# A change to a kernel

A Trainium2 kernel in raw Bass. Each change is traced through the code before it is run; then its result is given, and at the end why.

## The inputs

From the reference program:

~~~python
D_MODEL = 2048
BATCH = 1
SEQ = 256
DEPTH = 1
HEAD_DIM = 128
D_MIX = D_MODEL
GLA_HEADS = D_MIX // 2 // HEAD_DIM
GLA_DK = HEAD_DIM // 2
GLA_DV = HEAD_DIM
GLA_RANK = 16
GLA_TAU = 16.0
GLA_CHUNK = 64
FOX_HEADS = D_MIX // 4 // HEAD_DIM
FOX_BLOCK = 128
MEM_HEADS = 4
MEM_TOKENS = 256
N_OUT_HEADS = GLA_HEADS + FOX_HEADS + MEM_HEADS
D_FF = 4 * D_MODEL
EPS = 1e-6
N_MIXERS = 2
N_A_LAYERS = (DEPTH + N_MIXERS - 1) // N_MIXERS
N_B_LAYERS = DEPTH // N_MIXERS
HGRN_EXPAND = 128
HGRN_HEADS = D_MODEL // HGRN_EXPAND
HGRN_KEY_DIM = HGRN_HEADS * HGRN_EXPAND
HGRN_HEAD_V = D_MODEL // HGRN_HEADS
CHUNK = 64
CONV_WIDTH = 3
FFN_DIM = 5632
_drawn_inputs = setup_inputs
def setup_inputs(seed=0):
    out = dict(first_inputs(seed))
    for name, value in second_inputs(seed + 1).items():
        if name != "x":
            out[name + "_2"] = value
    return out
def setup_inputs(seed=0):
    import zlib
    import numpy as np
    out = dict(_drawn_inputs(seed))
    spreads = {}
    factors = {'fox_q_norm_g': 8.0,
     'fox_k_norm_g': 8.0,
     'mem_norm_g': 6.067,
     'mem_q_norm_g': 8.0,
     'mem_k_norm_g': 8.0,
     'out_norm_g': 4.189,
     'hgrn_gnorm_2': 141.343,
     'norm_pre_mix_2': 15.488,
     'norm_post_mix_2': 29.932,
     'norm_pre_ffn_2': 4.294,
     'norm_post_ffn_2': 77.729,
     'mlp_norm_g': 3.337}
    for name, (base, spread) in spreads.items():
        noise = np.random.default_rng([zlib.crc32(name.encode()), seed]).standard_normal(out[name].shape)
        drawn = base * np.exp(spread * noise) if base else spread * noise
        out[name] = __import__('jax').numpy.asarray(drawn.astype(out[name].dtype))
    for name, factor in factors.items():
        out[name] = (out[name] * factor).astype(out[name].dtype)
    return out
~~~

## The kernel

This version passes the check below. Parts that the changes do not touch are left out, as marked.

~~~python
from contextlib import ExitStack
import numpy as np
import concourse.bass as bass
from concourse import mybir
F32 = mybir.dt.float32
F32R = mybir.dt.float32r
BF16 = mybir.dt.bfloat16
U8 = mybir.dt.uint8
ALU = mybir.AluOpType
ACT = mybir.ActivationFunctionType
AX = mybir.AxisListType
P = 128
T = 256
TT = T // P
D = 2048
KC = D // P
COLS = 512
WIN = 2
RAW_SLOTS = 6
AHEAD = 5
DFF = 4 * D
FF_BLOCKS = DFF // D
FFN = 5632
FFN_BLOCKS = FFN // COLS
HEADS4 = 4
GROUPS = D // COLS
LEVELS = 7
EPS = 1e-6
HEAD_DIM = 128
GLA_DK = 64
GLA_TAU = 16.0
NEG = -1e30
GQ, GK, GV, GG, GA, FQ, FK, FV, FG, FF, MQ, MG = (
    0, 512, 1024, 2048, 3072, 3088, 3600, 4112, 4624, 5136, 5140, 5652)
VEC = {}
# ... lines 36 to 41 left out
VECS = _at
MEM_SET, X_SET, MLP_SET, PREMIX_SET, PREFFN_SET = range(5)
O_EVENT = {2: 1, 3: 2, 0: 3, 1: 4}
class Job:
    def __init__(self, kind, act, weight, rows, col, needs, buf, start, offset=0):
        self.kind, self.act, self.weight, self.rows, self.col = kind, act, weight, tuple(rows), col
        self.needs, self.buf, self.start, self.offset = needs, buf, start, offset
        self.windows = len(self.rows) // WIN
        self.end = start + self.windows - 1
    def chunk(self, i):
        return self.rows[i] - self.offset
class Plan:
    def __init__(self):
        self.jobs, self.early, self.late, self.windows = [], {}, {}, 0
    def job(self, kind, act, weight, col, rows=range(KC), needs=None, offset=0):
        j = Job(kind, act, weight, rows, col, needs, len(self.jobs) % 2, self.windows, offset)
        self.jobs.append(j)
        self.windows += j.windows
        return j
    def put(self, w, name, *args):
        self.late.setdefault(w, []).append((name, *args))
    def put_early(self, w, name, *args):
        self.early.setdefault(w, []).append((name, *args))
EVENTS = {
# ... lines 66 to 107 left out
    "f_sigmoid": dict(f_sigmoid=1),
    "f_make": dict(f_ready=1),
    "q_evict": dict(q_scaled=1),
    "q_sigmoid": dict(gate_sigmoid=1),
    "q_make": dict(hgrn_ready=1),
    "hgrn_diagonal": dict(scored=1, diagonal=1),
    "hgrn_level": dict(scored=1, stepped=1),
    "hgrn_across": dict(scored=1, across=1),
    "hgrn_attend": dict(attended=1),
    "m_part": dict(m_set=1),
    "m_join": dict(m_added=1),
    "m_square": dict(m_squared=1),
    "m_gain": dict(m_gained=1),
# ... lines 121 to 132 left out
KINDS = sorted({k for e in EVENTS.values() for k in e})
EMPTIES = {"copy_job": "copied", "sigmoid_gate": "sigmoid_gated", "silu_gate": "silu_gated",
# ... lines 135 to 170 left out
        elif name in ("fv", "gv0", "gv1"):
            p.put_early(j.end, "copy_job", j.buf, {"fv": "vf", "gv0": "gv0", "gv1": "gv1"}[name], "x")
        elif name in ("fg", "mg"):
            p.put_early(j.end, "sigmoid_gate", j.buf, name)
        elif name in ("gg0", "gg1"):
# ... lines 176 to 183 left out
        end = start + 2 * HEADS4
# ... lines 185 to 190 left out
    for level in range(LEVELS):
# ... lines 192 to 199 left out
def plan_out(p):
    late, whole = range(8, KC), list(range(8, KC)) + list(range(8))
    last = None
    for c, rows in ((1, late), (0, whole), (1, range(8)), (2, whole), (3, whole)):
        j = last = p.job("tokens", "B", "w_out", c * COLS, rows=rows, needs=("o_low", None))
        p.put_early(j.end, "add_to_h", j.buf, c)
        if rows is not late:
            plan_turn(p, j.end + 2, c, "mlp_g", "A")
    return last
def plan_turn(p, w, c, vector, to):
    p.put(w, "h_turn", vector, to, 2 * c)
    p.put(w, "h_turn", vector, to, 2 * c + 1)
    p.put(w, "h_square", c)
    if c == GROUPS - 1:
        p.put(w, "h_stat")
# ... lines 215 to 228 left out
def plan_hgrn(p):
    for g in range(GROUPS):
        needs = ("low_made", PREMIX_SET) if g == 0 else None
        base = p.windows
        for direction in (0, 1):
# ... lines 234 to 239 left out
            p.put(j.end + 1, "f_make", direction, g)
        j = p.job("features", "A", "hgrn_w_in", g * COLS)
        p.put_early(j.end, "q_evict", j.buf)
        p.put(j.end, "q_sigmoid")
        p.put(j.end + 1, "q_make")
        p.put(base + 26, "hgrn_diagonal")
        for i in range(2 * LEVELS):
            p.put(base + 27 + i * 12 // 14, "hgrn_level", i // 2, i % 2)
        j = p.job("tokens", "A", "hgrn_w_in", 3 * D + g * COLS)
        p.put_early(j.end, "copy_job", j.buf, "v", "h")
        j = p.job("tokens", "A", "hgrn_w_in", 4 * D + g * COLS)
        p.put(base + 39, "hgrn_across")
        p.put_early(j.end, "silu_gate", j.buf, "g")
        p.put(base + 41, "hgrn_attend")
# ... lines 254 to 272 left out
    end = p.windows - 1
# ... lines 274 to 284 left out
    def up(which, b):
        needs = ("low_made", PREFFN_SET) if b == 0 else None
        j = p.job("features", "A", "ffn_w_in", b * COLS + (FFN if which == "value" else 0), needs=needs)
        p.put_early(j.end, "z_evict", j.buf)
        p.put(j.end, "conv_mid", which, b)
        p.put(j.end + 1, "conv_side", which, b)
        if which == "gate":
            p.put(j.end + 2, "gate_sigmoid")
            p.put(j.end + 3, "gate_mul")
        else:
            p.put(j.end + 1, "y_mul")
            p.put(j.end + 2, "y_split", b)
# ... lines 297 to 319 left out
PLAN = Plan()
# ... lines 321 to 324 left out
HGRN_END = PLAN.windows
plan_hgrn_out(PLAN)
FFN_START = PLAN.windows
plan_ffn(PLAN)
WINDOW = [(j, k) for j in PLAN.jobs for k in range(j.windows)]
assert len(WINDOW) == PLAN.windows and max(max(PLAN.early), max(PLAN.late)) < PLAN.windows
class Counts:
    def __init__(self):
        self.n = {}
    def at(self, kind, ahead=0):
        return self.n.get(kind, 0) + ahead
    def add(self, name):
        for kind, by in EVENTS[name].items():
            self.n[kind] = self.n.get(kind, 0) + by
def walk(counts, window, split, stage):
    for w in range(-AHEAD, PLAN.windows):
        if w >= 0:
            window(w)
        for name, *args in PLAN.early.get(w, ()):
            stage(w, name, *args)
            counts.add(name)
        if w + AHEAD < PLAN.windows:
            split(w, w + AHEAD)
        for name, *args in PLAN.late.get(w, ()):
            stage(w, name, *args)
            counts.add(name)
def emptied():
    counts, held, at = Counts(), [[], []], {}
# ... lines 353 to 355 left out
    def stage(w, name, *args):
        if name in EMPTIES and args[0] is not None:
            buf = args[0]
            at[held[buf][seen[buf]]] = (EMPTIES[name], counts.at(EMPTIES[name], 1))
            seen[buf] += 1
# ... lines 361 to 363 left out
EMPTIED = emptied()
def build(nc, d, out):
    ctx = ExitStack()
    with ctx:
        def sb(name, shape, dt=F32):
            return ctx.enter_context(nc.sbuf_tensor(name, shape, dt))
        def sem(name):
            return ctx.enter_context(nc.semaphore(name))
# ... lines 372 to 376 left out
        H = sb("H", [P, TT, D])
        M = sb("M", [P, TT, D])
        slots = sb("slots", [P, 10, 1024])
        vec = sb("vec", [P, VECS])
        ident = sb("ident", [P, P])
        ones = sb("ones", [P, P])
        diag = sb("diag", [P, TT, P])
        R = sb("R", [P, T])
        ident16 = sb("ident16", [P, P], BF16)
        causal16 = sb("causal16", [P, TT, T], BF16)
        sibling = sb("sibling", [P, 2 * LEVELS, 64], U8)
        half = sb("half", [P, 8])
        sums = sb("sums", [P, 8])
        col_sums = sb("col_sums", [P, TT, GROUPS])
        msq = sb("msq", [P, 8])
        rstd = sb("rstd", [P, 8])
        rstd_in = {n: sb(f"rstd_{n}", [P, TT]) for n in ("mem", "x", "h")}
# ... lines 394 to 399 left out
        J = [ctx.enter_context(nc.psum_tensor(f"job{b}", [P, 2, COLS], F32)) for b in range(2)]
        att = ctx.enter_context(nc.psum_tensor("att", [P, 4, COLS], F32))
# ... lines 402 to 404 left out
        a_slot = lambda i: slots[:, i, :]
        a2 = lambda i: slots[:, i:i + 2, :].rearrange("p a n -> p (a n)")
        by_token = lambda ap: ap.rearrange("p (a b) -> p a b", a=2)
        by_feature = lambda ap: ap.rearrange("p (c t) -> p c t", t=T)
        job_features = lambda buf: J[buf][:, :, :].rearrange("p a (b t) -> p (a b) t", t=T)
        in_t = {"mem": by_feature(Mf), "x": by_feature(Hf)}
        in_squares = {"mem": (a_slot(2), a_slot(3)), "x": (a_slot(8), a_slot(9))}
        in_gain = {"mem": "mem_g", "x": "attn_g"}
        sibling_raw = slots[:, 7, 0:2 * LEVELS * 64].rearrange("p (l c) -> p l c", l=2 * LEVELS)
        causal_raw = slots[:, 6, 512:1024].rearrange("p (i j) -> p i j", i=TT)
        B1 = {"mkT": a_slot(0), "mv": a_slot(1), "qTf": a_slot(4), "kTf": a_slot(5), "vf": a_slot(6),
              "fg": a_slot(7), "qTm": a_slot(8), "mg": a_slot(9), "gv0": a_slot(0), "gv1": a_slot(1),
              "gg0": a_slot(2), "gg1": a_slot(3), "v": a_slot(4), "g": a_slot(5)}
        square, normed_heads = a_slot(2), a_slot(3)
        small_raw = a2(4)
# ... lines 420 to 425 left out
        probsT = m_slot(3)[:, 512:1024].rearrange("p (i j c) -> p i j c", i=TT, j=TT)
        gla = {"E": m_slot(0), "KS": m_slot(1), "QP": m_slot(2), "q": a_slot(7)}
        gla_diag = a2(4)
        gla_off = a_slot(6)
        gated = m_slot(3)
        junk = slots[:, 9, 0:COLS]
        hg = {"QP": [a_slot(0), a_slot(1)], "KS": [a_slot(2), a_slot(3)], "f": [a_slot(6), a_slot(7)],
              "q": a_slot(8), "diag": a_slot(9), "sig": m_slot(0), "kk": m_slot(1), "off": m_slot(1),
              "sq": m_slot(2)}
        post_g = a2(6)
        z_conv, y_gate, y_value, y_sig, y = a_slot(0), a_slot(1), a_slot(2), a_slot(3), a_slot(4)
        def V(name, i=0, n=1):
            at, size = VEC[name]
            return vec[:, at + i:at + i + n]
        def m_block(c, last):
            if last:
                return M[:, :, c * COLS:(c + 1) * COLS]
            return by_token(a_slot(c))
# ... lines 444 to 453 left out
        S = {k: sem(k) for k in KINDS}
        def wait(engine, counts, kind, ahead=1):
            value = counts.at(kind, ahead)
            if value > 0:
                engine.wait_ge(S[kind], value)
        def hview(ap, m):
            return ap.rearrange("p (n two m) -> p n two m", two=2, m=m)
        def o_first(who, g):
            return {"gla0": 0, "gla1": 4, "fox": 8, "mem": 12, "hgrn": 4 * (g or 0)}[who]
        def conv_w(which, b, x, tap):
            at = VEC["conv"][0] + tap + 3 * (x + 4 * b) + (FFN // P * 3 if which == "value" else 0)
            return vec[:, at:at + 1]
        block = ctx.enter_context(nc.Block())
        @block.sync
        def _(sp):
# ... lines 469 to 472 left out
            def load(w):
                if w >= RAW_SLOTS:
                    sp.wait_ge(low_ready, w - RAW_SLOTS + 1)
                sp.dma_start(raw[:, w % RAW_SLOTS, :, :], d["weights"][w]).then_inc(raw_loaded[w % RAW_SLOTS], 16)
            sp.dma_start(vec[:, 0:cut], d["vecs"][:, 0:cut]).then_inc(gains_loaded, 16)
            for w in range(4):
                first[w]()
                load(w)
            sp.dma_start(ident[:, :], d["ident"]).then_inc(const_loaded, 16)
            sp.dma_start(vec[:, cut:VECS], d["vecs"][:, cut:VECS]).then_inc(const_loaded, 16)
            load(4)
            load(5)
            sp.dma_start(sibling_raw, d["sibling"]).then_inc(const_loaded, 16)
            sp.dma_start(causal_raw, d["causal"]).then_inc(const_loaded, 16)
            for w in range(6, PLAN.windows):
                load(w)
# ... lines 489 to 492 left out
                elif w == 10:
                    sp.dma_start(small_raw, d["w_small"]).then_inc(small_loaded, 16)
                    sp.dma_start(w2, d["w2"]).then_inc(small_loaded, 16)
                elif w == 30:
                    sp.wait_ge(S["low_made"], KC)
                    sp.wait_ge(S["in_squared"], 2)
                    sp.dma_start(H[:, :, :], d["x"].rearrange("(t p) n -> p t n", p=P)).then_inc(h_loaded, 16)
                elif w == HGRN_END + 10:
                    sp.wait_ge(S["stepped"], LEVELS + 2 * LEVELS * GROUPS)
                    sp.dma_start(post_g, d["post_mix_g"].partition_broadcast(P)).then_inc(post_g_loaded, 16)
                elif w == FFN_START + 40:
                    sp.wait_ge(S["m_gained"], GROUPS)
                    sp.dma_start(post_g, d["post_ffn_g"].partition_broadcast(P)).then_inc(post_g_loaded, 16)
            for c in range(GROUPS):
                sp.wait_ge(out_ready, c + 1)
                cols = slice(c * COLS, (c + 1) * COLS)
                sp.dma_start(out.rearrange("(t p) n -> p t n", p=P)[:, :, cols], H[:, :, cols]).then_inc(stored, 16)
            sp.wait_ge(stored, 16 * GROUPS)
        @block.gpsimd
        def _(pool):
            n = Counts()
            steps = [0]
            def done(ins):
                steps[0] += 1
                ins.then_inc(pool_self, 1)
                pool.wait_ge(pool_self, steps[0])
# ... lines 519 to 521 left out
            def stage(w, name, *a):
                if name == "square_in":
                    acc, part = in_squares[a[0]]
                    for i in range(4):
                        pool.wait_ge(in_loaded[a[0]][i], 16)
                        piece = in_t[a[0]][:, 4 * i:4 * i + 4, :]
                        done(nc.gpsimd.tensor_tensor(by_feature(acc if i == 0 else part), piece, piece, ALU.mult))
                        if i > 0:
                            done(nc.gpsimd.tensor_tensor(acc, acc, part, ALU.add))
                    done(nc.gpsimd.tensor_tensor(acc[:, 0:512], acc[:, 0:512], acc[:, 512:1024], ALU.add))
                    nc.gpsimd.tensor_tensor(acc[:, 0:256], acc[:, 0:256], acc[:, 256:512], ALU.add)\
                        .then_inc(S["in_squared"], 1)
                elif name in ("stat_in", "h_stat"):
                    to, kind = (rstd_in[a[0]], "rstd_in") if name == "stat_in" else (rstd_in["h"], "rstd_h")
                    wait(pool, n, "mean_square")
                    if name == "h_stat":
                        wait(pool, n, "diag_made", 0)
                        wait(pool, n, "silu_gated", 0)
                        wait(pool, n, "h_added", 0)
                    nc.gpsimd.tensor_tensor(to[:, :], msq[:, 0:TT], half[:, 0:TT], ALU.pow).then_inc(S[kind], 1)
                elif name in ("head_norm", "o_norm", "post_stat"):
                    cols = TT if name == "post_stat" else 8
                    wait(pool, n, "mean_square")
                    wait(pool, n, "o_ready", 0)
                    wait(pool, n, "head_normed", 0)
                    nc.gpsimd.tensor_tensor(rstd[:, 0:cols], msq[:, 0:cols], half[:, 0:cols],
                                            ALU.pow).then_inc(S["rstd"], 1)
            walk(n, lambda w: None, lambda w, s: None, stage)
        @block.tensor
        def _(pe):
            n = Counts()
            waited = {}
            def once(kind, value):
                if value > waited.get(kind, 0):
                    waited[kind] = value
                    pe.wait_ge(S[kind], value)
# ... lines 558 to 595 left out
            def h_turn(vector, i):
                bank = i % 4
                if i == 0:
                    for kind in ("o_low", "head_out", "across", "rows_ready", "diagonal", "stepped", "attended"):
                        wait(pe, n, kind, 0)
                wait(pe, n, "h_added", 0)
                wait(pe, n, "low_made", -3)
                for c in range(2):
                    for t in range(TT):
                        mm = nc.tensor.transpose(att[:, bank, (2 * c + t) * P:(2 * c + t + 1) * P],
                                                 H[:, t, (2 * i + c) * P:(2 * i + c + 1) * P], ident[:, :])
                mm.then_inc(S["turned"], 1)
            def head_turn(src, event_in, event_out):
                pe.wait_ge(const_loaded, 64)
                wait(pe, n, event_in, 0)
                wait(pe, n, "head_out", 0)
                wait(pe, n, "o_low", 0)
                for h in range(HEADS4):
                    for t in range(TT):
                        at = h * T + t * P
                        mm = nc.tensor.transpose(att[:, 2 + at // COLS, at % COLS:at % COLS + P],
                                                 src[:, t * COLS + h * P:t * COLS + (h + 1) * P], ident[:, :])
                mm.then_inc(S[event_out], 1)
            def stat_in(who):
                pe.wait_ge(ones_set, 1)
                wait(pe, n, "in_squared", 0)
                wait(pe, n, "mean_square", 0)
                acc = in_squares[who][0]
                for t in range(TT):
                    mm = nc.tensor.matmul(att[:, 1, t * P:(t + 1) * P], acc[:, t * P:(t + 1) * P], ones[:, :],
                                          start=True, stop=True)
                mm.then_inc(S["in_summed"], 1)
            def rows():
                wait(pe, n, "diag_made", 0)
                for kind in ("low_made", "mean_square", "stepped", "across"):
                    wait(pe, n, kind, 0)
                nc.tensor.matmul(att[:, 1, 0:T], ones[:, :], diag[:, :, :].rearrange("p t c -> p (t c)"),
                                 start=True, stop=True).then_inc(S["rows_done"], 1)
            def small_product():
                wait(pe, n, "small_low", 0)
                wait(pe, n, "low_made", 0)
                for c in range(KC):
                    for wt, a in ((small_high, act_high["A"]), (small_high, act_low["A"]),
                                  (small_low, act_high["A"])):
                        mm = nc.tensor.matmul(att[:, 0, 0:T], wt[:, c * P:(c + 1) * P], a[:, c, :],
                                              start=c == 0 and a is act_high["A"] and wt is small_high,
                                              stop=c == KC - 1 and wt is small_low)
                mm.then_inc(S["small_done"], 1)
            def decay_product():
                pe.wait_ge(small_loaded, 32)
                wait(pe, n, "small_out", 0)
                wait(pe, n, "rows_ready", 0)
                for f in range(4):
                    mm = nc.tensor.matmul(att[:, f // 2, (f % 2) * T:(f % 2 + 1) * T], w2[:, f * P:(f + 1) * P],
                                          ga_sb[0:32, :], start=True, stop=True)
                mm.then_inc(S["decay_done"], 1)
# ... lines 652 to 668 left out
            def turn_probs(h):
                wait(pe, n, "probs", 0)
                wait(pe, n, "probs_t", 0)
                for i in range(TT):
                    for j in range(TT):
                        mm = nc.tensor.transpose(att[:, 1, (2 * i + j) * P:(2 * i + j + 1) * P],
                                                 probs[:, i, j * P:(j + 1) * P], ident[:, :])
                mm.then_inc(S["probs_turned"], 1)
# ... lines 677 to 689 left out
            def gla_head(x, head, tokens):
                at = (head // 2) * T
                lanes = slice(GLA_DK * (head % 2), GLA_DK * (head % 2) + GLA_DK)
                return x[lanes, at + tokens.start:at + tokens.stop]
            def gla_diagonal():
# ... lines 695 to 705 left out
                mm.then_inc(S["scored"], 1)
            def gla_level(level):
                m = 1 << level
                wait(pe, n, "diagonal", 0)
                wait(pe, n, "stepped", 0)
                for head in range(8):
                    for t in range(TT):
                        at = ((head // 2) * 2 + t) * 64
                        tok = slice(t * P, (t + 1) * P)
                        mm = nc.tensor.matmul(att[:, head % 2, at:at + 64], gla_head(gla["KS"], head, tok),
                                              hview(gla_head(gla["QP"], head, tok), m)[:, :, 1, :],
                                              start=True, stop=True)
                mm.then_inc(S["scored"], 1)
            def gla_across():
                wait(pe, n, "stepped", 0)
                for head in range(8):
                    at = (head // 2) * P
                    mm = nc.tensor.matmul(att[:, head % 2, at:at + P], gla_head(gla["KS"], head, slice(0, P)),
                                          gla_head(gla["QP"], head, slice(P, T)), start=True, stop=True)
                mm.then_inc(S["scored"], 1)
            def gla_attend(half_):
                wait(pe, n, "across", 0)
                wait(pe, n, "copied", 0)
                wait(pe, n, "stepped", 0)
                wait(pe, n, "o_low", 0)
                v = B1[f"gv{half_}"]
                for i in range(TT):
# ... lines 733 to 744 left out
            def hgrn_diagonal():
                wait(pe, n, "hgrn_ready", 0)
                wait(pe, n, "across", 0)
                wait(pe, n, "rows_ready", 0)
                for h in range(HEADS4):
                    for t in range(TT):
                        at = (2 * h + t) * P
                        tok = slice(h * T + t * P, h * T + (t + 1) * P)
                        mm = nc.tensor.matmul(att[:, at // COLS, at % COLS:at % COLS + P], hg["kk"][:, tok],
                                              hg["q"][:, tok], start=True, stop=True)
                mm.then_inc(S["scored"], 1)
            def hgrn_level(level, direction):
                m = 1 << level
                wait(pe, n, "diagonal", 0)
                wait(pe, n, "stepped", -1)
                for h in range(HEADS4):
                    for t in range(TT):
                        at = (2 * h + t) * 64
                        tok = slice(h * T + t * P, h * T + (t + 1) * P)
                        mm = nc.tensor.matmul(att[:, direction, at:at + 64], hg["KS"][direction][:, tok],
                                              hview(hg["QP"][direction][:, tok], m)[:, :, 1 - direction, :],
                                              start=True, stop=True)
                mm.then_inc(S["scored"], 1)
            def hgrn_across():
                wait(pe, n, "stepped", 0)
                for direction in (0, 1):
                    for h in range(HEADS4):
                        keys = slice(h * T + direction * P, h * T + (direction + 1) * P)
                        queries = slice(h * T + (1 - direction) * P, h * T + (2 - direction) * P)
                        mm = nc.tensor.matmul(att[:, direction, h * P:(h + 1) * P], hg["KS"][direction][:, keys],
                                              hg["QP"][direction][:, queries], start=True, stop=True)
                mm.then_inc(S["scored"], 1)
            def hgrn_attend():
                wait(pe, n, "across", 0)
                wait(pe, n, "copied", 0)
                wait(pe, n, "stepped", 0)
                wait(pe, n, "o_low", 0)
                v = B1["v"]
                for i in range(TT):
                    for h in range(HEADS4):
                        o = att[:, 2 + i, h * P:(h + 1) * P]
                        at = (2 * h + i) * P
                        nc.tensor.matmul(o, hg["diag"][:, at:at + P],
                                         v[:, i * COLS + h * P:i * COLS + (h + 1) * P], start=True, stop=False)
                        at, j = (1 - i) * COLS + h * P, 1 - i
                        mm = nc.tensor.matmul(o, hg["off"][:, at:at + P],
                                              v[:, j * COLS + h * P:j * COLS + (h + 1) * P],
                                              start=False, stop=True)
                mm.then_inc(S["attended"], 1)
            def stage(w, name, *args):
                if name == "h_turn":
                    h_turn(args[0], args[2])
                elif name == "rows":
                    rows()
                elif name == "head_turn":
                    head_turn(normed_heads, "head_normed", "head_turned")
                elif name == "o_turn":
                    head_turn(gated, "o_ready", "o_turned")
                elif name in ("stat_in", "small_product", "decay_product", "logits", "turn_probs", "attend",
                              "gla_diagonal", "gla_level", "gla_across", "gla_attend", "hgrn_diagonal",
                              "hgrn_level", "hgrn_across", "hgrn_attend"):
                    {"stat_in": stat_in, "small_product": small_product, "decay_product": decay_product,
                     "logits": logits, "turn_probs": turn_probs, "attend": attend,
                     "gla_diagonal": gla_diagonal, "gla_level": gla_level, "gla_across": gla_across,
                     "gla_attend": gla_attend, "hgrn_diagonal": hgrn_diagonal, "hgrn_level": hgrn_level,
                     "hgrn_across": hgrn_across, "hgrn_attend": hgrn_attend}[name](*args)
            walk(n, window, lambda w, s: None, stage)
        @block.scalar
        def _(act):
            n = Counts()
            steps = [0]
            def done(ins):
                steps[0] += 1
                ins.then_inc(act_self, 1)
                act.wait_ge(act_self, steps[0])
            def split(w, s):
                act.wait_ge(raw_loaded[s % RAW_SLOTS], 16 * (s // RAW_SLOTS + 1))
                if w >= 0:
                    act.wait_ge(window_done, w + 1)
                nc.scalar.activation(w_high[:, s % AHEAD, :, :], raw[:, s % RAW_SLOTS, :, :], ACT.Copy)\
                    .then_inc(high_ready, 1)
            as_att = lambda: att[:, 2:4, :]
            def stage(w, name, *a):
# ... lines 828 to 919 left out
                elif name == "rows":
                    wait(act, n, "rows_done")
                    wait(act, n, "small_out", 0)
                    wait(act, n, "q_scaled", 0)
                    nc.scalar.activation(R[:, :], att[:, 1, 0:T], ACT.Copy).then_inc(S["rows_ready"], 1)
                elif name == "logits":
                    wait(act, n, "row_max")
# ... lines 927 to 933 left out
                elif name == "o_square":
                    who = a[0]
                    wait(act, n, "mean_square", 0)
                    if who in ("fox", "mem"):
                        wait(act, n, "o_divided", 0)
# ... lines 939 to 954 left out
                                                       scale=V("out_g", first + h))
                    ins.then_inc(S["o_high"], 1)
                elif name == "hgrn_diagonal":
                    wait(act, n, "scored")
                    wait(act, n, "attended", 0)
                    nc.scalar.activation(by_token(hg["diag"]), att[:, 0:2, :], ACT.Copy).then_inc(S["diagonal"], 1)
                elif name in ("gla_across", "hgrn_across"):
                    wait(act, n, "scored")
                    to = gla_off if name == "gla_across" else hg["off"]
                    nc.scalar.activation(by_token(to), att[:, 0:2, :], ACT.Copy).then_inc(S["across"], 1)
                elif name == "u_evict":
                    buf, j = a
                    act.wait_ge(window_done, w + 1)
                    wait(act, n, "u_squared", -1)
                    nc.scalar.activation(by_token(a_slot(j % 2)), J[buf][:, :, :], ACT.Copy).then_inc(S["u_copied"], 1)
                elif name == "u_split":
                    j = a[0]
                    wait(act, n, "u_squared", 0)
                    nc.scalar.activation(act_high["B"][:, 4 * j:4 * j + 4, :], by_feature(a_slot(2 + j % 2)),
                                         ACT.Copy).then_inc(S["u_high"], 1)
                elif name == "f_sigmoid":
                    direction = a[0]
                    f, k = hg["f"][direction], hg["KS"][direction]
                    wait(act, n, "f_scaled", 0)
                    wait(act, n, "scored", 0)
                    done(nc.scalar.activation(k, f, ACT.Sigmoid, scale=-1.0))
                    nc.scalar.activation(f, f, ACT.Sigmoid).then_inc(S["f_sigmoid"], 1)
                elif name == "q_sigmoid":
                    wait(act, n, "q_scaled", 0)
                    wait(act, n, "silu_gated", 0)
                    nc.scalar.activation(hg["sig"], hg["q"], ACT.Sigmoid).then_inc(S["gate_sigmoid"], 1)
                elif name == "m_part":
                    buf, c = a
                    act.wait_ge(window_done, w + 1)
                    wait(act, n, "scored", 0)
                    nc.scalar.activation(m_block(c, False), J[buf][:, :, :], ACT.Copy).then_inc(S["m_set"], 1)
                elif name == "m_square":
                    buf, c = a
                    last = n.at("m_gained") >= GROUPS
                    act.wait_ge(window_done, w + 1)
                    wait(act, n, "mean_square", 0)
                    wait(act, n, "attended", 0)
                    wait(act, n, "h_squared", 0)
# ... lines 998 to 1032 left out
            def constants():
                act.wait_ge(const_loaded, 64)
                nc.scalar.activation(ident16[:, :], ident[:, :], ACT.Copy).then_inc(consts16, 1)
                nc.scalar.activation(causal16[:, :, :], causal_raw, ACT.Copy).then_inc(consts16, 1)
                nc.scalar.activation(sibling[:, :, :], sibling_raw, ACT.Copy).then_inc(sibling_ready, 1)
                act.wait_ge(lb_step, 1)
                nc.scalar.activation(lb[:, :], lb[:, :], ACT.Exp).then_inc(lb_exp, 1)
            walk(n, lambda w: None, split, stage)
        @block.vector
        def _(dve):
            n = Counts()
            steps = [0]
            def done(ins):
                steps[0] += 1
                ins.then_inc(dve_self, 1)
                dve.wait_ge(dve_self, steps[0])
            def split(w, s):
                dve.wait_ge(high_ready, s + 1)
                nc.vector.tensor_tensor(w_low[:, s % AHEAD, :, :], raw[:, s % RAW_SLOTS, :, :],
                                        w_high[:, s % AHEAD, :, :].bitcast(F32), ALU.subtract).then_inc(low_ready, 1)
# ... lines 1053 to 1055 left out
            def mean_square(src, cols, size):
                nc.vector.tensor_scalar(msq[:, 0:cols], src, 1.0 / size, EPS, ALU.mult, ALU.add)\
                    .then_inc(S["mean_square"], 1)
            def column_stat():
                done(nc.vector.tensor_reduce(sums[:, 0:TT], col_sums[:, :, :], AX.X, ALU.add))
                mean_square(sums[:, 0:TT], TT, D)
            gate_of = {"fox": B1["fg"], "mem": B1["mg"], "gla0": B1["gg0"], "gla1": B1["gg1"], "hgrn": B1["g"]}
            def step_blocks(ap, m, side):
                return hview(ap, m)[:, :, side, :]
            def total(ap, m, side, width):
                return hview(ap, m)[:, :, side, m - 1:m].to_broadcast([P, width // (2 * m), m])
            def stage(w, name, *a):
# ... lines 1068 to 1210 left out
                elif name == "o_turn":
# ... lines 1212 to 1219 left out
                    else:
                        for h in range(HEADS4):
                            ins = nc.vector.scalar_tensor_tensor(
                                act_low["B"][:, first + h, :], o[:, h, :], V("out_g", first + h),
                                act_high["B"][:, first + h, :].bitcast(F32), ALU.mult, ALU.subtract)
                    ins.then_inc(S["o_low"], 1)
                elif name == "gla_q":
                    dve.wait_ge(window_done, w + 1)
# ... lines 1228 to 1230 left out
                elif name == "gla_k":
# ... lines 1232 to 1235 left out
                    nc.vector.tensor_tensor(by_feature(gla["KS"]), job_features(a[0]), R4, ALU.mult)\
                        .then_inc(S["gla_k_made"], 1)
                    nc.vector.tensor_tensor(gla["QP"], gla["q"], gla["E"], ALU.mult).then_inc(S["gla_ready"], 1)
                elif name == "gla_diagonal":
                    wait(dve, n, "scored")
                    nc.vector.tensor_tensor(gla_diag.rearrange("p (x c) -> p x c", c=P),
                                            att[:, :, :].rearrange("p a (x c) -> p (a x) c", c=P),
                                            ident[:, :].unsqueeze(1).to_broadcast([P, 16, P]), ALU.mult)\
                        .then_inc(S["diagonal"], 1)
                elif name == "gla_level":
                    level, m = a[0], 1 << a[0]
                    wait(dve, n, "scored")
                    wait(dve, n, "diagonal", 0)
                    pick = sibling[:, level, :].rearrange("p (n m) -> p n m", m=m).unsqueeze(1)\
                        .to_broadcast([P, 8, 64 // m, m])
                    step(gla["QP"], gla["KS"], gla["E"], m, 0)
                    for par in range(2):
                        to = gla_diag[:, par * 1024:(par + 1) * 1024]\
                            .rearrange("p (x n two m) -> p x n two m", x=8, two=2, m=m)[:, :, :, 1, :]
                        ins = nc.vector.copy_predicated(to, pick, att[:, par, :].rearrange(
                            "p (x n m) -> p x n m", x=8, m=m))
                    ins.then_inc(S["stepped"], 1)
                    if level < LEVELS - 1:
                        double(gla["E"], m)
                elif name == "hgrn_level":
                    level, direction = a
                    m = 1 << level
                    wait(dve, n, "scored")
                    wait(dve, n, "diagonal", 0)
                    wait(dve, n, "stepped", 0)
                    pick = sibling[:, direction * LEVELS + level, :].rearrange("p (n m) -> p n m", m=m)\
                        .unsqueeze(1).to_broadcast([P, 8, 64 // m, m])
                    step(hg["QP"][direction], hg["KS"][direction], hg["f"][direction], m, direction)
                    to = hg["diag"].rearrange("p (x n two m) -> p x n two m", x=8, two=2, m=m)
                    nc.vector.copy_predicated(to[:, :, :, 1 - direction, :], pick,
                                              att[:, direction, :].rearrange("p (x n m) -> p x n m", x=8, m=m))\
                        .then_inc(S["stepped"], 1)
                    if level < LEVELS - 1:
                        double(hg["f"][direction], m)
                elif name == "add_to_h":
                    buf, c = a
                    dve.wait_ge(window_done, w + 1)
                    dve.wait_ge(h_loaded, 16)
                    wait(dve, n, "h_added", 0)
                    hh = H[:, :, c * COLS:(c + 1) * COLS]
# ... lines 1281 to 1302 left out
                                            act_high["B"][:, 4 * j:4 * j + 4, :].bitcast(F32), ALU.subtract)\
                        .then_inc(S["u_low"], 1)
                elif name == "f_evict":
                    buf, direction = a
                    dve.wait_ge(window_done, w + 1)
                    wait(dve, n, "rows_ready", 0)
                    wait(dve, n, "stepped", 0)
                    nc.vector.tensor_tensor(by_feature(hg["f"][direction]), job_features(buf), R4, ALU.mult)\
                        .then_inc(S["f_scaled"], 1)
                elif name == "f_make":
                    direction, g = a
                    f, k = hg["f"][direction], hg["KS"][direction]
                    wait(dve, n, "f_sigmoid", 0)
                    for h in range(HEADS4):
# ... lines 1317 to 1319 left out
                        ins = nc.vector.tensor_scalar(k[:, x], k[:, x], one_minus_lb[:, i], None, ALU.mult)
                    ins.then_inc(S["f_ready"], 1)
                elif name == "q_evict":
                    buf = a[0]
                    dve.wait_ge(window_done, w + 1)
                    wait(dve, n, "scored", 0)
                    nc.vector.tensor_tensor(by_feature(hg["q"]), job_features(buf), R4, ALU.mult)\
                        .then_inc(S["q_scaled"], 1)
                elif name == "q_make":
                    wait(dve, n, "gate_sigmoid", 0)
                    wait(dve, n, "f_ready", 0)
                    wait(dve, n, "attended", 0)
                    wait(dve, n, "across", 0)
                    done(nc.vector.tensor_tensor(hg["q"], hg["q"], hg["sig"], ALU.mult))
                    nc.vector.tensor_tensor(hg["QP"][0], hg["q"], hg["f"][0], ALU.mult)
                    nc.vector.tensor_tensor(hg["QP"][1], hg["q"], hg["f"][1], ALU.mult)
# ... lines 1336 to 1350 left out
                elif name == "m_gain":
# ... lines 1352 to 1354 left out
                    dve.wait_ge(post_g_loaded, 32 if last else 16)
                    wait(dve, n, "scored", 0)
                    to = m_block(c, last)
                    gain = post_g[:, c * COLS:(c + 1) * COLS].unsqueeze(1).to_broadcast([P, TT, COLS])
# ... lines 1359 to 1407 left out
            def step(qp, ks, f, m, direction):
                ahead, behind = (1, 0) if direction == 0 else (0, 1)
                q = step_blocks(qp, m, ahead)
                k = step_blocks(ks, m, behind)
                nc.vector.tensor_tensor(q, q, total(f, m, behind, 1024), ALU.mult)
                nc.vector.tensor_tensor(k, k, total(f, m, ahead, 1024), ALU.mult)
            def double(f, m):
                dve.wait_ge(S["stepped"], n.at("stepped", 1))
                t = hview(f, m)
                done(nc.vector.tensor_tensor(t[:, :, 1, m - 1:m], t[:, :, 0, m - 1:m], t[:, :, 1, m - 1:m],
                                             ALU.mult))
# ... lines 1419 to 1439 left out
def kernel(**inputs):
# ... lines 1441 to 1443 left out
    def columns(v):
        return v.reshape(-1, P).T
    def on_rows(v, rows, height=P):
        out = np.zeros((height,) + v.shape[1:], v.dtype)
        out[rows] = v
        return out
# ... lines 1450 to 1457 left out
             "lb": np.concatenate([columns(a["hgrn_lower_bounds_2"][i, 0]) for i in (0, 1)], 1), "conv": conv}
    w_small = np.zeros((KC, P, P), np.float32)
    w_in = a["w_in"].reshape(KC, P, -1)
    w_small[:, :, 16:32] = w_in[:, :, GA:GA + 16]
    w_small[:, :, 0:P:32] = w_in[:, :, FF:FF + 4]
    j = np.arange(P)[:, None]
    sibling = []
    for direction in (0, 1):
        for level in range(LEVELS):
            m, c = 1 << level, np.arange(64)[None]
            i = c // m * 2 * m + (1 - direction) * m + c % m
            sibling.append(j // m == (i // m) ^ 1)
    i, jj = np.arange(T).reshape(TT, P).T[:, :, None], np.arange(T)[None, None]
    sources = {"w_in": a["w_in"], "w_mem_kv": a["w_mem_kv"], "w_out": a["w_out"], "w_up": a["w_up"],
               "w_down": a["w_down"], "hgrn_w_in": a["hgrn_w_in_2"][0], "hgrn_w_out": a["hgrn_w_out_2"][0],
               "ffn_w_in": a["ffn_w_in_2"][0], "ffn_w_out": a["ffn_w_out_2"][0]}
    weights = np.empty((PLAN.windows, P, WIN, COLS), np.float32)
    for w, (j, k) in enumerate(WINDOW):
# ... lines 1476 to 1478 left out
    def turned(v):
        return v.T.reshape(KC, P, T).transpose(1, 0, 2)
# ... lines 1481 to 1492 left out
    d = {k: nc.dram_tensor("in_" + k, v.shape, mybir.dt.from_np(v.dtype), kind="ExternalInput").ap()
         for k, v in arrays.items()}
    out = nc.dram_tensor("out", (T, D), F32, kind="ExternalOutput").ap()
# ... lines 1496 to 1499 left out
~~~

## The check

Each version is built for the chip and then run in the instruction-level simulator with its race detector on. The run must end, and the outputs must be finite and agree with the reference within bounds. A version can fail by a data race, a semaphore race, a deadlock, NaN or inf, wrong values, a read of memory that it has not written, or a refusal by the build. The simulator fills memory that was never written with NaN and refuses most reads of bytes that still belong to an earlier tile.

## Change 1, to the kernel above

~~~diff
--- before.py
+++ after.py
@@ -111,7 +111,7 @@
     "q_sigmoid": dict(gate_sigmoid=1),
     "q_make": dict(hgrn_ready=1),
     "hgrn_diagonal": dict(scored=1, diagonal=1),
-    "hgrn_level": dict(scored=1, stepped=1),
+    "hgrn_level": dict(scored=1, stepped=1, picked=1),
     "hgrn_across": dict(scored=1, across=1),
     "hgrn_attend": dict(attended=1),
     "m_part": dict(m_set=1),
@@ -243,8 +243,8 @@
         p.put(j.end, "q_sigmoid")
         p.put(j.end + 1, "q_make")
         p.put(base + 26, "hgrn_diagonal")
-        for i in range(2 * LEVELS):
-            p.put(base + 27 + i * 12 // 14, "hgrn_level", i // 2, i % 2)
+        for level in range(LEVELS):
+            p.put(base + 27 + level * 11 // 6, "hgrn_level", level)
         j = p.job("tokens", "A", "hgrn_w_in", 3 * D + g * COLS)
         p.put_early(j.end, "copy_job", j.buf, "v", "h")
         j = p.job("tokens", "A", "hgrn_w_in", 4 * D + g * COLS)
@@ -384,7 +384,7 @@
         R = sb("R", [P, T])
         ident16 = sb("ident16", [P, P], BF16)
         causal16 = sb("causal16", [P, TT, T], BF16)
-        sibling = sb("sibling", [P, 2 * LEVELS, 64], U8)
+        sibling = sb("sibling", [P, LEVELS, P], U8)
         half = sb("half", [P, 8])
         sums = sb("sums", [P, 8])
         col_sums = sb("col_sums", [P, TT, GROUPS])
@@ -410,7 +410,7 @@
         in_t = {"mem": by_feature(Mf), "x": by_feature(Hf)}
         in_squares = {"mem": (a_slot(2), a_slot(3)), "x": (a_slot(8), a_slot(9))}
         in_gain = {"mem": "mem_g", "x": "attn_g"}
-        sibling_raw = slots[:, 7, 0:2 * LEVELS * 64].rearrange("p (l c) -> p l c", l=2 * LEVELS)
+        sibling_raw = slots[:, 7, 0:LEVELS * P].rearrange("p (l c) -> p l c", l=LEVELS)
         causal_raw = slots[:, 6, 512:1024].rearrange("p (i j) -> p i j", i=TT)
         B1 = {"mkT": a_slot(0), "mv": a_slot(1), "qTf": a_slot(4), "kTf": a_slot(5), "vf": a_slot(6),
               "fg": a_slot(7), "qTm": a_slot(8), "mg": a_slot(9), "gv0": a_slot(0), "gv1": a_slot(1),
@@ -429,7 +429,7 @@
         gla_off = a_slot(6)
         gated = m_slot(3)
         junk = slots[:, 9, 0:COLS]
-        hg = {"QP": [a_slot(0), a_slot(1)], "KS": [a_slot(2), a_slot(3)], "f": [a_slot(6), a_slot(7)],
+        hg = {"QP": [a_slot(1), a_slot(0)], "KS": [a_slot(2), a_slot(3)], "f": [a_slot(7), a_slot(6)],
               "q": a_slot(8), "diag": a_slot(9), "sig": m_slot(0), "kk": m_slot(1), "off": m_slot(1),
               "sq": m_slot(2)}
         post_g = a2(6)
@@ -458,6 +458,12 @@
                 engine.wait_ge(S[kind], value)
         def hview(ap, m):
             return ap.rearrange("p (n two m) -> p n two m", two=2, m=m)
+        def crossed(slot, start, n, m):
+            base = slots[:, slot, start:start + n]
+            return bass.AP(base.tensor, base.offset, [list(base.ap[0]), [2 * m, n // (2 * m)], [1024 + m, 2], [1, m]])
+        def block_totals(slot, at, step, n, m):
+            base = slots[:, slot, at:at + 1]
+            return bass.AP(base.tensor, base.offset, [list(base.ap[0]), [2 * m, n // (2 * m)], [step, 2], [0, m]])
         def o_first(who, g):
             return {"gla0": 0, "gla1": 4, "fox": 8, "mem": 12, "hgrn": 4 * (g or 0)}[who]
         def conv_w(which, b, x, tap):
@@ -498,7 +504,7 @@
                     sp.wait_ge(S["in_squared"], 2)
                     sp.dma_start(H[:, :, :], d["x"].rearrange("(t p) n -> p t n", p=P)).then_inc(h_loaded, 16)
                 elif w == HGRN_END + 10:
-                    sp.wait_ge(S["stepped"], LEVELS + 2 * LEVELS * GROUPS)
+                    sp.wait_ge(S["picked"], LEVELS * GROUPS)
                     sp.dma_start(post_g, d["post_mix_g"].partition_broadcast(P)).then_inc(post_g_loaded, 16)
                 elif w == FFN_START + 40:
                     sp.wait_ge(S["m_gained"], GROUPS)
@@ -753,20 +759,23 @@
                         mm = nc.tensor.matmul(att[:, at // COLS, at % COLS:at % COLS + P], hg["kk"][:, tok],
                                               hg["q"][:, tok], start=True, stop=True)
                 mm.then_inc(S["scored"], 1)
-            def hgrn_level(level, direction):
+            def hgrn_level(level):
                 m = 1 << level
+                bank = 2 * (level % 2)
                 wait(pe, n, "diagonal", 0)
-                wait(pe, n, "stepped", -1)
+                wait(pe, n, "stepped", 0)
+                wait(pe, n, "picked", -1)
+                wait(pe, n, "o_low", 0)
                 for h in range(HEADS4):
                     for t in range(TT):
-                        at = (2 * h + t) * 64
-                        tok = slice(h * T + t * P, h * T + (t + 1) * P)
-                        mm = nc.tensor.matmul(att[:, direction, at:at + 64], hg["KS"][direction][:, tok],
-                                              hview(hg["QP"][direction][:, tok], m)[:, :, 1 - direction, :],
+                        at = (2 * h + t) * P
+                        mm = nc.tensor.matmul(att[:, bank + at // COLS, at % COLS:at % COLS + P],
+                                              crossed(2, h * T + t * P, P, m), crossed(0, h * T + t * P, P, m),
                                               start=True, stop=True)
                 mm.then_inc(S["scored"], 1)
             def hgrn_across():
                 wait(pe, n, "stepped", 0)
+                wait(pe, n, "picked", 0)
                 for direction in (0, 1):
                     for h in range(HEADS4):
                         keys = slice(h * T + direction * P, h * T + (direction + 1) * P)
@@ -777,7 +786,7 @@
             def hgrn_attend():
                 wait(pe, n, "across", 0)
                 wait(pe, n, "copied", 0)
-                wait(pe, n, "stepped", 0)
+                wait(pe, n, "picked", 0)
                 wait(pe, n, "o_low", 0)
                 v = B1["v"]
                 for i in range(TT):
@@ -1246,8 +1255,7 @@
                     level, m = a[0], 1 << a[0]
                     wait(dve, n, "scored")
                     wait(dve, n, "diagonal", 0)
-                    pick = sibling[:, level, :].rearrange("p (n m) -> p n m", m=m).unsqueeze(1)\
-                        .to_broadcast([P, 8, 64 // m, m])
+                    pick = step_blocks(sibling[:, level, :], m, 1).unsqueeze(1).to_broadcast([P, 8, 64 // m, m])
                     step(gla["QP"], gla["KS"], gla["E"], m, 0)
                     for par in range(2):
                         to = gla_diag[:, par * 1024:(par + 1) * 1024]\
@@ -1258,20 +1266,22 @@
                     if level < LEVELS - 1:
                         double(gla["E"], m)
                 elif name == "hgrn_level":
-                    level, direction = a
-                    m = 1 << level
+                    level, m = a[0], 1 << a[0]
+                    bank = 2 * (level % 2)
                     wait(dve, n, "scored")
                     wait(dve, n, "diagonal", 0)
-                    wait(dve, n, "stepped", 0)
-                    pick = sibling[:, direction * LEVELS + level, :].rearrange("p (n m) -> p n m", m=m)\
-                        .unsqueeze(1).to_broadcast([P, 8, 64 // m, m])
-                    step(hg["QP"][direction], hg["KS"][direction], hg["f"][direction], m, direction)
-                    to = hg["diag"].rearrange("p (x n two m) -> p x n two m", x=8, two=2, m=m)
-                    nc.vector.copy_predicated(to[:, :, :, 1 - direction, :], pick,
-                                              att[:, direction, :].rearrange("p (x n m) -> p x n m", x=8, m=m))\
+                    queries, keys = crossed(0, 0, 1024, m), crossed(2, 0, 1024, m)
+                    nc.vector.tensor_tensor(queries, queries, block_totals(6, 2 * m - 1, 1024 - m, 1024, m), ALU.mult)
+                    nc.vector.tensor_tensor(keys, keys, block_totals(7, 2 * m - 1, -1024 - m, 1024, m), ALU.mult)\
                         .then_inc(S["stepped"], 1)
+                    pick = sibling[:, level, :].unsqueeze(1).to_broadcast([P, 8, P])
+                    nc.vector.copy_predicated(heads8(hg["diag"]), pick, att[:, bank:bank + 2, :].rearrange(
+                        "p a (x c) -> p (a x) c", c=P)).then_inc(S["picked"], 1)
                     if level < LEVELS - 1:
-                        double(hg["f"][direction], m)
+                        dve.wait_ge(S["stepped"], n.at("stepped", 1))
+                        t = slots[:, 6:8, :].rearrange("p d (n two m) -> p d n two m", two=2, m=m)
+                        done(nc.vector.tensor_tensor(t[:, :, :, 1, m - 1], t[:, :, :, 0, m - 1], t[:, :, :, 1, m - 1],
+                                                     ALU.mult))
                 elif name == "add_to_h":
                     buf, c = a
                     dve.wait_ge(window_done, w + 1)
@@ -1306,7 +1316,7 @@
                     buf, direction = a
                     dve.wait_ge(window_done, w + 1)
                     wait(dve, n, "rows_ready", 0)
-                    wait(dve, n, "stepped", 0)
+                    wait(dve, n, "picked", 0)
                     nc.vector.tensor_tensor(by_feature(hg["f"][direction]), job_features(buf), R4, ALU.mult)\
                         .then_inc(S["f_scaled"], 1)
                 elif name == "f_make":
@@ -1461,12 +1471,7 @@
     w_small[:, :, 16:32] = w_in[:, :, GA:GA + 16]
     w_small[:, :, 0:P:32] = w_in[:, :, FF:FF + 4]
     j = np.arange(P)[:, None]
-    sibling = []
-    for direction in (0, 1):
-        for level in range(LEVELS):
-            m, c = 1 << level, np.arange(64)[None]
-            i = c // m * 2 * m + (1 - direction) * m + c % m
-            sibling.append(j // m == (i // m) ^ 1)
+    sibling = [j // (1 << level) == (np.arange(P)[None] // (1 << level)) ^ 1 for level in range(LEVELS)]
     i, jj = np.arange(T).reshape(TT, P).T[:, :, None], np.arange(T)[None, None]
     sources = {"w_in": a["w_in"], "w_mem_kv": a["w_mem_kv"], "w_out": a["w_out"], "w_up": a["w_up"],
                "w_down": a["w_down"], "hgrn_w_in": a["hgrn_w_in_2"][0], "hgrn_w_out": a["hgrn_w_out_2"][0],
~~~

### Trace

1. The diff in order:
   - `EVENTS`: `hgrn_level` gains `picked=1`, so semaphore `picked` is created from `KINDS`.
   - Plan: 14 stages (level, direction) become 7 at `base + 27 + level * 11 // 6`.
   - `sibling` becomes [P, 7, 128], and `sibling_raw` follows.
   - `hg`: `QP` is now slots (1, 0), `f` slots (7, 6); `KS` stays (2, 3).
   - New helpers `crossed` and `block_totals` build access patterns on `slots`.
   - SP: the wait before `post_g` becomes `picked` >= 28.
   - PE: `hgrn_level` writes banks 0-1 or 2-3; `hgrn_across` and `hgrn_attend` wait on `picked`.
   - DVE: the GLA mask, the hgrn level body, and `f_evict`'s wait.
   - Host: `sibling` has 7 arrays of [128, 128].

2. Plan and counts. The levels fall at base+27, 28, 30, 32, 34, 36, 38. The diagonal is at base+26 and across at base+39, so the order holds. Each stage raises `scored` once (PE's `mm.then_inc`), `stepped` once (keys) and `picked` once (copy). Per group that is 7 each, and 28 `picked` over four groups, matching SP's `LEVELS * GROUPS`. All `picked` increments come from DVE.

3. Does `crossed` select the right halves? Its free pairs are [2m, n/2m], [1024+m, 2], [1, m].
   - For `crossed(0, ...)`, even blocks come from slot 0 = `QP[1]` and odd blocks from slot 1 at +m = `QP[0]`. The old step multiplied `ahead` 1 for direction 0 (odd) and 0 for direction 1 (even), so these agree.
   - For `crossed(2, ...)`, even is slot 2 = `KS[0]` and odd is slot 3 = `KS[1]`, agreeing with `behind`.
   - Traversal is natural token order: with m=64 and start 896, offsets 896..959 of slot 0 then 960..1023 of slot 1, with no overrun.

4. Totals. Queries use `block_totals(6, 2m-1, 1024-m)`: even reads slot 6 (`f[1]`) at 2m-1, the odd block's total; odd reads slot 7 (`f[0]`) at m-1. The old `total(f, m, behind)` asks for exactly those. Keys use base slot 7 at 2m-1 with step -1024-m: even reads `f[0]` at 2m-1, odd reads `f[1]` in slot 6 at m-1. For m=1: slot 7 offset 1, then 7168+1-1025 = 6144, slot 6 offset 0. For m=64, group 7: 896+127 = 1023, inside slot 7. The four reads match the old `ahead` and `behind` choices.

5. Are the patterns legal? Each has a partition dim plus three free dims, starting at partition 0. The Trainium skill's SBUF page describes operands as start address plus 4-D steps within one partition; the largest step, 1088, fits 16 bits, and every offset stays inside the 10240-element row. A backwards step is ordinary there. The DVE page speaks of three 3-D patterns for a two-tensor op, which three free dims fit. Both SBUF inputs start in quadrant 0, so the different-quadrant hang does not apply. The matmul names 128 stationary and 128 moving columns into a 128-column fp32 output, inside one bank.

6. Scores and mask. Key j in an even block uses `KS[0]` and query i in an odd block uses `QP[0]`; that is the forward product. The mirrored pair gives the backward product. The other pairs hold finite unused products, and the mask `j//m == (i//m)^1` drops them. `hg["diag"]` was viewed as x=8 by 128 before, and bank columns (2h+t)*128 have that order. GLA's `step_blocks(sibling[:, level, :], m, 1)` selects queries with odd i//m, the same 64 columns as the old direction-0 mask. `heads8` is not on a printed line, nor is how `kernel` stacks `sibling`; the old list of 14 [128, 64] arrays had to become [P, 14, 64], and the same stacking gives [P, 7, 128].

7. PSUM reuse. Level 0 writes banks 0-1 after `wait(pe, n, "diagonal", 0)`, following the ACT copy of the diagonal. Level 1 writes 2-3, where the previous group's head output lived: is that evicted? `hgrn_attend` of the previous group is at base+1 of this one; `wait(pe, n, "o_low", 0)` covers its final evacuation if walked by base+28. The plan's tail is partly hidden; 27 windows separate them. Level 2 returns to 0-1: `picked` has two walked increments, minus 1, so level 0's copy is required. Level 6 likewise requires level 4's. While DVE copies level l, PE writes the other bank pair, so no bank is shared. Across (banks 0-1) waits for all `picked`; attend (2-3) also does. `rows` later waits `across`, whose ACT copy follows PE's wait on all picks.

8. QP/KS hazards. PE level l waits `stepped` 0, so keys l-1 have finished, and queries precede them in the strict FIFO. DVE multiplies in place only after `wait(dve, n, "scored")` for the same level. Across waits for the seventh `stepped`.

9. DVE's own `wait(dve, n, "stepped", 0)` is removed. Can level l+1 read stale QP, or its copy overtake the old copy into `diag`? After copy l come `dve.wait_ge(S["stepped"], n.at("stepped", 1))` and a `done(...)` doubling. The first proves keys l complete; the second waits on `dve_self` of an instruction queued behind copy l. The PSUM page calls VectorE strict FIFO, and the unchanged GLA path likewise signals two predicated copies by the second. The new totals are complete through `done`. Level 6 skips doubling, but nothing further in the group steps, and attend waits `picked`. The doubling starts after the keys and queries have read f.

10. Doubling view: `t[:, :, :, 1, m - 1]` is [P, 2, 512/m], both directions at once, with sources from the same positions as the old calls. `stepped` plus one is reached by the keys issued just above it, so DVE does not block itself.

11. Next group and tail. `f_evict` waits `picked` 0: copy 6 follows the last reads of f. At g=0 that wait is empty and the GLA `stepped` wait goes; `window_done` there comes from PE after it passed the GLA attends, which waited `stepped`. `post_g` lands in slots 6-7 after 28 picks, behind the last step's reads. `q_make` still waits `across`, so PE has read QP; swapping two slots moves no write outside slots 0-1 or 6-7.

12. Weighing. No printed line gives a fault: patterns, masks, counts and bank rotation agree. The riskiest new access is PE's odd levels in banks 2-3, closed by `wait(pe, n, "o_low", 0)` at first use and `wait(pe, n, "picked", -1)` afterwards; the next is the DVE self-ordering, closed by the `done` doubling. Remaining doubt lies in the unseen `heads8` and in the builder's treatment of the hand-made patterns. A pass is forecast.

Verdict before the run: it passes the check (chance of passing: 83 in 100).

### Result

The version was refused by the build.

~~~text
AssertionError: matmul: the stationary operand (lhsT) lowers to [[10240, 128], [2, 64], [1025, 2]], which must be a [K, M] pattern with exactly one free dimension (got 3 dims including the partition dim); slice or rearrange lhsT so its free dims merge (the compiler back end: "RHS AP can only have one free dimension")
  line 820, in _: walk(n, window, lambda w, s: None, stage)
  line 349, in walk: stage(w, name, *args)
  line 815, in stage: {"stat_in": stat_in, "small_product": small_product, "decay_product": decay_product,
  line 772, in hgrn_level: mm = nc.tensor.matmul(att[:, bank + at // COLS, at % COLS:at % COLS + P],
~~~

## Trying a fix

The build refuses the PE matmul in `hgrn_level`. Its stationary operand is `crossed(2, h * T + t * P, P, m)`; at m=1 the pairs [2, 64], [1025, 2] and [1, 1] lower to the message's [2, 64], [1025, 2], two free dimensions after the partition pair [10240, 128]. The stationary side may have one. Step 5 counted 128 columns but not the dimensions. Alternating `KS[0]` and `KS[1]` blocks across two slots cannot merge into one stride. A repair has to load each direction's 128 contiguous keys separately, as the old line did, yet leave both results interleaved in token order, so the single masked copy stays. Gathering keys into a new tile would need more space and DVE work. The other printed matmuls slice their stationary operands plainly; the remaining `crossed` uses are DVE operands.

~~~diff
--- before.py
+++ after.py
@@ -770,7 +770,10 @@
                     for t in range(TT):
                         at = (2 * h + t) * P
-                        mm = nc.tensor.matmul(att[:, bank + at // COLS, at % COLS:at % COLS + P],
-                                              crossed(2, h * T + t * P, P, m), crossed(0, h * T + t * P, P, m),
-                                              start=True, stop=True)
+                        tok = slice(h * T + t * P, h * T + (t + 1) * P)
+                        scores = hview(att[:, bank + at // COLS, at % COLS:at % COLS + P], m)
+                        for direction in (0, 1):
+                            mm = nc.tensor.matmul(scores[:, :, 1 - direction, :], hg["KS"][direction][:, tok],
+                                                  hview(hg["QP"][direction][:, tok], m)[:, :, 1 - direction, :],
+                                                  start=True, stop=True)
                 mm.then_inc(S["scored"], 1)
             def hgrn_across():
~~~

Each stationary operand is now one contiguous run of 128 keys. Direction 0 fills the odd query blocks and direction 1 the even ones, so all 128 columns are written before the single `scored` increment, and the mask keeps the same pairs. Nothing accumulates, so a second `start=True` in the bank does no harm to earlier data. The new risk is the strided PSUM output; the DVE patterns, not yet reached by the build, may hide another fault. A pass is likelier than not. Chance of passing: 75 in 100.

The patched version passed the check.

The run confirms that 128 contiguous keys make a legal stationary operand and that the strided PSUM output passes; the patched version was not run on a chip. The fault is cured, not silenced. Given up is the merged matmul: each level again issues 16, while DVE's merged work stays. "Gathering keys into a new tile would need more space and DVE work" is too strong: ScalarE makes copies here too. For the same reason a repair does not have to load the two directions separately; keys gathered into one contiguous run would also keep the rule. Step 5 did count the dimensions, three free ones, but held them against no limit of the stationary operand.

## Why change 1 failed

The message itself gives the rule: a stationary operand is a [K, M] pattern whose free dimensions merge into one. No level escaped it, since at m = 64 the pairs [1088, 2] and [1, 64] still remain. Before the change `hg["KS"][direction][:, tok]` was a plain slice, and the strided `hview` stood on the moving side, where several free dimensions are accepted.

On a chip. The build refuses this version, so no program exists and nothing reaches a chip.

The trace in hindsight. Step 5 failed. It judged all the crossed patterns together, "a partition dim plus three free dims", from the general operand layout and the DVE's 3-D patterns, and for PE checked only the column counts and that the output stays inside one bank. It assumed one limit for stationary and moving operands. The printed code gave a warning: its matmuls take plain slices as lhsT, such as `wt[:, c * P:(c + 1) * P]`, and keep multi-dimensional views for the moving side. A stationary operand with several free pairs was new among the printed matmuls and needed its own test.

Step 12 ranked bank reuse as the riskiest access and left the "hand-made patterns" as a vague doubt. Its "No printed line gives a fault: patterns, masks, counts and bank rotation agree" was false for the patterns. The patched version keeps the bank rotation, the waits and the DVE patterns, and it passed, so the doubt belonged on the one operand whose role had its own limit.

To carry over. When a change replaces a matmul's sliced lhsT with a hand-built or strided view, reduce that view to its free pairs at every loop value and check that they merge into one each time; a view accepted as the moving operand does not show that it is accepted as the stationary one.
